# A change to a kernel

A Trainium2 kernel in raw Bass for eight cores. Each change is traced through the code before it is run; then its result is given, and at the end why.

## The inputs

From the reference program:

~~~python
D_MODEL = 1024
BATCH = 2
SEQ = 8192
DEPTH = 1
HEAD_DIM = 64
N_HEADS = (D_MODEL // 2) // HEAD_DIM
N_KV_HEADS = max(1, N_HEADS // 4)
GROUP = N_HEADS // N_KV_HEADS
ATTN_WIDTH = N_HEADS * HEAD_DIM
KV_WIDTH = N_KV_HEADS * HEAD_DIM
WINDOW = 128
BLOCK = 128
POOL_WINDOWS = (2, 4, 8, 16)
N_POOL_GROUPS = len(POOL_WINDOWS)
POOL_WIDTH = D_MODEL // 2
POOL_GROUP_DIM = POOL_WIDTH // N_POOL_GROUPS
D_FF = 4 * D_MODEL
IN_WIDTH = POOL_WIDTH + ATTN_WIDTH + 2 * KV_WIDTH + 2 * D_MODEL
RMS_EPS = 1e-5
NEG_INF = -1e30
ALIBI_SLOPES = np.array([2.0 ** (-8.0 * (h + 1) / N_HEADS) for h in range(N_HEADS)], dtype=np.float32)
kernel_name = "hybrid_pool_swa_gated_block"
def setup_inputs(seed: int = 0) -> dict:
    key = jax.random.key(seed)
    ks = jax.random.split(key, 16)
    f32 = jnp.float32
    nrm = lambda k, shape, fan_in: jax.random.normal(k, shape, f32) * (fan_in ** -0.5)
    return {
        "x": jax.random.normal(ks[0], (BATCH, SEQ, D_MODEL), f32),
        "norm_mix": 1.0 + 0.1 * jax.random.normal(ks[1], (DEPTH, D_MODEL), f32),
        "w_in": nrm(ks[2], (DEPTH, D_MODEL, IN_WIDTH), D_MODEL),
        "pool_w": nrm(ks[3], (DEPTH, N_POOL_GROUPS, POOL_GROUP_DIM, POOL_GROUP_DIM), POOL_GROUP_DIM),
        "pool_b": 0.02 * jax.random.normal(ks[4], (DEPTH, N_POOL_GROUPS, POOL_GROUP_DIM), f32),
        "pool_scale": 1.0 + 0.1 * jax.random.normal(ks[5], (DEPTH, POOL_WIDTH), f32),
        "attn_sinks": 0.5 * jax.random.normal(ks[6], (DEPTH, N_HEADS), f32),
        "p_pool": nrm(ks[7], (DEPTH, POOL_WIDTH, D_MODEL), POOL_WIDTH),
        "p_attn": nrm(ks[8], (DEPTH, ATTN_WIDTH, D_MODEL), ATTN_WIDTH),
        "w_out": nrm(ks[9], (DEPTH, D_MODEL, D_MODEL), D_MODEL),
        "norm_mlp": 1.0 + 0.1 * jax.random.normal(ks[10], (DEPTH, D_MODEL), f32),
        "w_up": nrm(ks[11], (DEPTH, D_MODEL, D_FF), D_MODEL),
        "w_down": nrm(ks[12], (DEPTH, D_FF, D_MODEL), D_FF),
        "norm_final": 1.0 + 0.1 * jax.random.normal(ks[13], (D_MODEL,), f32),
    }
~~~

## The kernel

This version passes the check below. Parts that the changes do not touch are left out, as marked.

~~~python
import numpy as np
from contextlib import ExitStack
import concourse.bass as bass
import concourse.mybir as mybir
from concourse.bass_utils import run_bass_kernel_spmd
F32 = mybir.dt.float32
BF16 = mybir.dt.bfloat16
ALU = mybir.AluOpType
AF = mybir.ActivationFunctionType
AX = mybir.AxisListType
NCORES = 8
D = 1024
T = 2048
NT = 16
DFF = 4096
EPS = 1e-5
SLOPES = [2.0 ** (-(h + 1)) for h in range(8)]
POOLW = (2, 4, 8, 16)
NCST = 96
ARENA_F32 = 53000
RING = 4
AHEAD = 7
TILES = [1, 2, 3, 4, 0] + list(range(5, 17))
TPOS = {k: p for p, k in enumerate(TILES)}
def slots():
    for k in (1, 2, 3, 4):
        yield ("x", k, 0)
    for s in range(4):
        line = [("v", s, 0), ("k", s, 0)]
        for c in range(4):
            line += [("q", s, c), ("p", s, c)]
        if s == 0:
            w = [("w", g, h) for g in range(4) for h in range(2)]
            line = line[:3] + w[:2] + [("q", 0, 1), ("p", 0, 0)] + w[2:4] + [("q", 0, 2), ("x", 0, 0), ("p", 0, 1)]
            line += w[4:6] + [("x", 5, 0), ("q", 0, 3), ("p", 0, 2), ("x", 6, 0)] + w[6:] + [("halo", 0, 0), ("p", 0, 3)]
            line += [("x", 7, 0), ("halop", 0, 0), ("x", 8, 0)]
        if 0 < s < 3:
            gap = len(line) // 4
            for n in range(4):
                line.insert(1 + n * (gap + 1), ("x", 4 * s + 5 + n, 0))
        yield from line
    for u in range(-AHEAD, 32):
        if u >= 0:
            yield ("ga", u // 8, u % 8)
            yield ("ma", u // 8, u % 8)
        if u + AHEAD < 32:
            yield ("gp", (u + AHEAD) // 8, (u + AHEAD) % 8)
            yield ("mp", (u + AHEAD) // 8, (u + AHEAD) % 8)
SLOTS = list(slots())
NS = len(SLOTS)
AT = {u: n for n, u in enumerate(SLOTS)}
COST = {"x": 0.5, "k": 1.75, "v": 1.8, "q": 1.75, "p": 1.75, "halo": 0.9, "halop": 0.9,
        "w": 0.3, "gp": 1.75, "ga": 1.75, "mp": 0.88, "ma": 0.88}
START = [0.0]
for kind, _, _ in SLOTS:
    START.append(START[-1] + COST[kind])
def slot_at(t):
    return min(NS - 1, sum(b <= t for b in START[1:]))
X_SQUARE, X_FACTOR, X_SCALE = ({k: slot_at(START[AT["x", k, 0]] - lead) for k in TILES[4:]}
                               for lead in (6.0, 4.2, 2.4))
BY_ACT = range(9, 17)
LAGS = (0.0, 0.5, 3.3, 6.5, 8.8, 11.5)
UNIT_LAGS = (0, 0, 2, 5, 7, 9)
DEEP = 14.0
GATES = [n for n, u in enumerate(SLOTS) if u[0] in ("gp", "mp", "ga", "ma")]
def half_block_slots():
    first = START[AT["halo", 0, 0] + 1]
    step = (START[AT["ma", 0, 0]] - DEEP - first) / 7
    later = (START[AT["ma", 3, 0]] - START[AT["ma", 0, 0]]) / 24
    out = []
    t = first
    for i in range(32):
        if i < 9:
            out.append([slot_at(t + lag) for lag in LAGS])
        else:
            u = i - 3
# ... lines 77 to 80 left out
HALF = half_block_slots()
SC_AT, BI_AT, EX_AT, NO_AT, TR_AT, PV_AT = ([[i for i in range(32) if HALF[i][f] == n] for n in range(NS)]
                                            for f in range(6))
def nth_sum(s, g, k):
    return 10 * s + g * (g + 1) // 2 + k
LAST_SUM = [(s, g) if k == g else None for s in range(4) for g in range(4) for k in range(g + 1)]
# ... lines 87 to 99 left out
SUMS_AT, MADE_AT, CARRIED_AT = pooling_slots()
assert all(CARRIED_AT[s, g] < AT["p", s + 1, g] for s in range(3) for g in range(4)), (CARRIED_AT, AT)
def build_program():
    nc = bass.Bass("TRN2", target_bir_lowering=False)
    def din(name, shape):
        return nc.dram_tensor(name, list(shape), F32, kind="ExternalInput").ap()
    x_d = din("x", [T, D])
    xh_d = din("xh", [128, D])
    wb_d = din("wb", [128, 6, 1024])
    wpt_d = din("wpt", [128, 4, 1024])
    gp_d = din("wgp", [128, 8, 1024])
    ga_d = din("wga", [128, 8, 1024])
    pp_d = din("wpp", [128, 8, 512])
    pa_d = din("wpa", [128, 8, 512])
    pool_w_d = din("pool_w", [4, 128, 128])
    w_out_d = din("w_out", [D, D])
    w_up_d = din("w_up", [D, DFF])
    w_dn_d = din("w_down", [DFF, D])
    cst_d = din("cst", [128, NCST])
    gf_d = din("gfb", [128, D])
    ident_d = din("ident", [128, 128])
    dm_d = din("dm", [128, 512])
    y_d = nc.dram_tensor("y", [T, D], F32, kind="ExternalOutput").ap()
    stack = ExitStack()
    arena = stack.enter_context(nc.sbuf_tensor("arena", [128, ARENA_F32], F32))
    psum = stack.enter_context(nc.psum_tensor("psum", [128, 4096], F32))
    def sb(off_bytes, nelem, dt):
        nb = nelem * (4 if dt == F32 else 2)
        assert off_bytes % 4 == 0 and nb % 4 == 0 and off_bytes + nb <= ARENA_F32 * 4, (off_bytes, nb)
        v = arena[:, off_bytes // 4:(off_bytes + nb) // 4]
        return v if dt == F32 else v.bitcast(dt)
    def bank(b):
        return psum[:, b * 512:(b + 1) * 512]
    def bank_bf(b):
        return bank(b).bitcast(BF16)
# ... lines 135 to 141 left out
    UTX = sb(UTX0, 20 * 1024, BF16).rearrange("p (t c k) -> p t c k", t=20, c=8)
    WGP = sb(WG0, 8 * 1024, BF16).rearrange("p (m c k) -> p m c k", m=8, c=8)
    WGA = sb(WG0 + 16384, 8 * 1024, BF16).rearrange("p (m c k) -> p m c k", m=8, c=8)
    WPP = sb(WG0 + 32768, 8 * 512, BF16).rearrange("p (m c k) -> p m c k", m=8, c=4)
    WPA = sb(WG0 + 40960, 8 * 512, BF16).rearrange("p (m c k) -> p m c k", m=8, c=4)
    WB = sb(WB0, 10 * 1024, BF16).rearrange("p (m c k) -> p m c k", m=10, c=8)
    WOUT = sb(WB0, 8 * 1024, BF16).rearrange("p (c n) -> p c n", c=8)
    SQF = sb(WB0 + 16384, 1024, BF16)
    QT = sb(QT0, 4 * 2048, BF16).rearrange("p (g n) -> p g n", g=4)
    PMT = sb(PMT0, 4 * 2048, BF16).rearrange("p (g n) -> p g n", g=4)
    HT = [sb(HB0 + 4096 * i, 1024, F32) for i in range(16)]
    ASB = [sb(HB0 + 4096 * i, 1024, F32).rearrange("p (h k) -> p h k", h=4) for i in range(2)]
    APN = [sb(HB0 + 8192 + 2048 * i, 1024, BF16).rearrange("p (h k) -> p h k", h=4) for i in range(2)]
    APT = [sb(HB0 + 12288 + 2048 * i, 1024, BF16).rearrange("p (g c n) -> p g c n", g=2, c=2) for i in range(2)]
    BIAS = sb(HB0 + 16384, 2048, BF16).rearrange("p (j n) -> p j n", j=2)
    KT = sb(HB0 + 20480, 2176, BF16)
    V = sb(HB0 + 24832, 17 * 128, BF16).rearrange("p (t k) -> p t k", t=17)
    UP = [sb(HB0 + 29184 + 2112 * g, 528, F32) for g in range(4)]
    SS = [sb(HB0 + 37632 + 2112 * i, 528, F32) for i in range(3)]
    DT = sb(HB0 + 43968, 512, F32)
    PW = sb(HB0 + 46016, 512, BF16).rearrange("p (g k) -> p g k", g=4)
    SQJ = sb(HB0 + 47040, 1024, BF16)
    XS = [sb(HB0 + 49152 + 4096 * i, 1024, F32) for i in range(3)] + [sb(WG0 + 32768 + 4096 * i, 1024, F32) for i in range(4)]
    WPT = PMT[:, :, 1024:2048]
    WARM = sb(PMT0, 640, BF16)
    XB = [sb(HB0 + 61440 + 2048 * i, 1024, BF16) for i in range(2)]
    TGP = [sb(HB0 + 49152 + 2048 * i, 512, F32) for i in range(8)]
    TGA = [sb(WB0 + 16384 + 2048 * i, 512, F32) for i in range(2)]
    BIASZ = sb(UTX0, 2048, BF16).rearrange("p (j n) -> p j n", j=2)
    DM = sb(UTX0 + 4096, 512, F32).rearrange("p (z n) -> p z n", z=2)
    XF = [sb(UTX0 + 32768 + 2048 * i, 1024, BF16) for i in range(2)]
    RL = [sb(UTX0 + 36864 + 2048 * i, 512, F32) for i in range(2)]
    STG = [dict(up=sb(base, 8 * 1024, BF16).rearrange("p (c n) -> p c n", c=8),
                dn=sb(base + 16384, 8 * 1024, BF16).rearrange("p (c n) -> p c n", c=8)) for base in (WG0, QT0)]
    A2T = [sb(WG0 + 32768 + i * 8192, 8 * 512, BF16).rearrange("p (c n) -> p c n", c=8) for i in range(2)]
    GF = sb(WB0, 1024, F32)
    OUTT = [sb(WB0 + 4096 + i * 4096, 1024, F32) for i in range(2)]
    IDENT = sb(PER0, 128, BF16)
    CST = sb(PER0 + 256, NCST, F32)
    G1, G2 = CST[:, 0:8], CST[:, 8:16]
    PB, PSC, SINK = CST[:, 16:20], CST[:, 20:24], CST[:, 24:32]
    INVC = CST[:, 32:96].rearrange("p (g k) -> p g k", g=4)
    STAT = sb(PER0 + 256 + 4 * NCST, 256, F32)
    st_ss = [STAT[:, i:i + 1] for i in range(4)]
    st_s2 = [STAT[:, 96 + i:97 + i] for i in range(4)]
    st_rs = [STAT[:, 4 + i:5 + i] for i in range(4)]
    NHALF = STAT[:, 8:9]
    PBS = STAT[:, 12:16]
    st_fix = [STAT[:, 16 + 16 * i:32 + 16 * i] for i in range(2)]
    st_nm = [STAT[:, 48 + 4 * i:52 + 4 * i] for i in range(4)]
    st_rsum = [STAT[:, 64 + 4 * i:68 + 4 * i] for i in range(4)]
    st_rd = [STAT[:, 80 + 4 * i:84 + 4 * i] for i in range(4)]
    w_up_v = w_up_d.rearrange("(c p) n -> p c n", p=128)
    w_dn_v = w_dn_d.rearrange("(c p) n -> p c n", p=128)
    y_v = y_d.rearrange("(t p) d -> t p d", p=128)
    def sem(name):
        return stack.enter_context(nc.semaphore(name))
    d_ident, d_cst, d_dm, d_pw, d_wout, d_gf = (sem("d_" + n) for n in ("ident", "cst", "dm", "pw", "wout", "gf"))
    d_x = [sem("d_x%d" % i) for i in range(7)]
    d_wb = [sem("d_wb%d" % c) for c in range(6)]
    d_wp = [sem("d_wp%d" % g) for g in range(4)]
    d_gp, d_ga, d_mp, d_ma = ([sem("d_%s%d" % (n, i)) for i in range(2)] for n in ("gp", "ga", "mp", "ma"))
# ... lines 204 to 209 left out
    x_squared, x_eps, x_rs, x_scaled = (sem("x_" + n) for n in ("squared", "eps", "rs", "scaled"))
# ... lines 211 to 221 left out
    def wait_full(eng, kind, s, c=0):
        n = AT[kind, s, c]
        eng.wait_ge(full[n % RING], n // RING + 1)
    def wait_out(eng, kind, s, c=0):
        n = AT[kind, s, c]
        eng.wait_ge(out[n % RING], n // RING + 1)
    def unit(s, m):
        return s * 8 + m
    def x_landed(eng, p):
        eng.wait_ge(d_x[p % 7], 16 * (p // 7 + 1))
    def u_cols(s, dc):
        return UTX[:, 4 + 4 * s:8 + 4 * s, dc, :]
    with nc.Block() as block:
        @block.tensor
        def _(pe):
            def dense(o, lhs, rhs, n):
                for dc in range(n):
                    ins = pe.matmul(o, lhs(dc), rhs(dc), start=(dc == 0), stop=(dc == n - 1))
                return ins
            def turn(xb, b):
                pt = bank_bf(b).rearrange("p (c k) -> p c k", c=8)
                for cc in range(8):
                    ins = pe.transpose(pt[:, cc, :], xb[:, cc * 128:(cc + 1) * 128], IDENT)
                return ins
            def scores(i):
# ... lines 247 to 249 left out
                if i == 0:
                    wait_out(pe, "halo", 0)
                else:
                    pe.wait_ge(sc_out, i)
# ... lines 254 to 259 left out
            def probs(i):
                apn = APN[i % 2]
                pt = bank_bf(6).rearrange("p (g c n) -> p g c n", g=2, c=2)
                pe.wait_ge(normed, i + 1)
                if i:
                    pe.wait_ge(pt_out, i)
                for h in range(4):
                    for kc in range(2):
                        ins = pe.transpose(pt[:, h // 2, kc, h % 2 * 128:h % 2 * 128 + 128],
                                           apn[:, h, kc * 128:(kc + 1) * 128], IDENT)
                ins.then_inc(pt_full, 1)
            def values(i):
                b, apt = i // 2, APT[i % 2]
                pe.wait_ge(pt_out, i + 1)
                if i:
                    pe.wait_ge(o_out, i)
                for kc in range(2):
                    for g in range(2):
                        ins = pe.matmul(bank(7)[g * 64:(g + 1) * 64, 0:256], V[:, b + kc, g * 64:(g + 1) * 64],
                                        apt[:, g, kc, :], start=(kc == 0), stop=(kc == 1))
                ins.then_inc(o_full, 1)
            def first_values(j):
                wait_out(pe, "x", j + 1)
                if j == 0:
                    pe.wait_ge(d_wb[1], 16)
                return dense(bank(AT["v", 0, 0] % RING)[:, j * 128:(j + 1) * 128],
                             lambda dc: UTX[:, 4 + j, dc, :], lambda dc: WB[:, 1, dc, :], 8)
            def keep_warm(n):
                for _ in range(n):
                    pe.matmul(bank(7), WARM[:, 0:128], WARM[:, 128:640], start=True, stop=True)
            pe.wait_ge(started, 2)
            keep_warm(24)
            for n, (kind, s, c) in enumerate(SLOTS):
# ... lines 293 to 295 left out
                    scores(i)
                for i in TR_AT[n]:
                    probs(i)
                o = bank(n % RING)
                if kind == "x":
                    if s == 1:
                        pe.wait_ge(d_ident, 16)
                    pe.wait_ge(x_scaled, TPOS[s] + 1)
                elif kind in "kv" and s != 0:
                    wait_out(pe, "x", 4 * s + 4)
                if s == 0 and kind in "kq":
                    pe.wait_ge(d_wb[0 if kind == "k" else 2 + c], 16)
                elif s == 0 and kind == "p":
                    for h in range(2):
                        wait_out(pe, "w", c, h)
                elif kind == "w":
                    if s == 0 and c == 0:
                        pe.wait_ge(d_pw, 16)
                    pe.wait_ge(d_wp[s], 16)
                elif kind == "halo":
                    wait_out(pe, "x", 0)
                elif kind == "halop":
# ... lines 318 to 375 left out
            def turn_h(t):
                pe.wait_ge(h_scaled, t + 1)
                if t >= 2:
                    pe.wait_ge(u2_out, t - 1)
                turn(XF[t % 2], 6 + t % 2).then_inc(h_turned, 1)
# ... lines 381 to 385 left out
            for t in range(NT):
                for hh in range(2):
                    if t >= 3:
                        pe.wait_ge(h_mid, 2 * (t - 3) + hh + 1)
                    dense(bank(2 * (t % 3) + hh), lambda j: UTX[:, t, j, :],
                          lambda j: WOUT[:, j, hh * 512:(hh + 1) * 512], 8).then_inc(wo_full, 1)
                if t == 2:
                    pe.wait_ge(pt_out, 32)
# ... lines 394 to 396 left out
            def up(sg, s):
# ... lines 398 to 405 left out
                for fc in range(8):
# ... lines 407 to 409 left out
                    dense(bank(fc % 4), lambda dc: buf["up"][:, dc, fc * 128:(fc + 1) * 128],
                          lambda dc: UTX[:, 4 * s:4 + 4 * s, dc, :], 8).then_inc(up_full, 1)
                    if q == 0 and fc == 0:
                        turn_h(14)
                    if q == 0 and fc == 3:
                        turn_h(15)
            def down(sg, s):
# ... lines 417 to 424 left out
                for ti in range(4):
                    for hh in range(2):
                        nd = 8 * q + 2 * ti + hh
                        if nd >= 4:
                            pe.wait_ge(h_added, nd - 3)
                        dense(bank(4 + nd % 4), lambda fc: a2[:, fc, ti * 128:(ti + 1) * 128],
                              lambda fc: buf["dn"][:, fc, hh * 512:(hh + 1) * 512], 8).then_inc(dn_full, 1)
            for q in range(17):
                if q < 16:
                    up(q // 4, q % 4)
                if q >= 1:
                    down((q - 1) // 4, (q - 1) % 4)
        @block.scalar
        def _(act):
            def square(k):
                p = TPOS[k]
                x_landed(act, p)
                if p:
                    act.wait_ge(x_squared, p)
                act.activation(SQJ, XS[p % 7], AF.Square, scale=1.0 / 32.0,
                               accum_out=st_ss[p % 4]).then_inc(x_squared, 1)
            def scale_x(k):
                p = TPOS[k]
                act.wait_ge(x_rs, p + 1)
                act.wait_ge(x_scaled, p)
                wait_full(act, "x", TILES[p - 2])
                act.activation(XB[p % 2], XS[p % 7], AF.Copy, scale=st_rs[p % 4]).then_inc(x_scaled, 1)
            def exps(i):
                asb, nm, rs = ASB[i % 2], st_nm[i % 4], st_rsum[i % 4]
                act.wait_ge(nmax, i + 1)
                for h in range(4):
                    ins = act.activation(asb[:, h, :], asb[:, h, :], AF.Exp, bias=nm[:, h:h + 1],
                                         accum_out=rs[:, h:h + 1])
                ins.then_inc(expd, 1)
            def probs_out(i):
                act.wait_ge(pt_full, i + 1)
                if i >= 2:
                    act.wait_ge(o_full, i - 1)
                act.copy(APT[i % 2], bank_bf(6).rearrange("p (g c n) -> p g c n", g=2, c=2)).then_inc(pt_out, 1)
            def values_out(i):
                b, j = i // 2, i % 2
                act.wait_ge(o_full, i + 1)
                act.copy(QT[:, 2 * j:2 * j + 2, b * 128:(b + 1) * 128],
                         bank(7)[:, 0:256].rearrange("p (c k) -> p c k", c=2)).then_inc(o_out, 1)
            for k in (2, 4):
                act.dma_start(out=XS[TPOS[k]], in_=x_d[(k - 1) * 128:k * 128, :]).then_inc(d_x[TPOS[k]], 16)
            act.wait_ge(started, 1)
            act.activation(st_s2[0], NHALF, AF.Exp).then_inc(warmed, 1)
            for k in TILES[:4]:
                square(k)
            for n, (kind, s, c) in enumerate(SLOTS):
                for k in TILES[4:]:
                    if X_SCALE[k] == n and k in BY_ACT:
                        scale_x(k)
                    if X_SQUARE[k] == n:
                        square(k)
                for i in PV_AT[n]:
# ... lines 482 to 491 left out
                elif kind == "q":
                    act.activation(QT[:, c, 512 * s:512 * s + 512], o, AF.Copy, scale=0.125).then_inc(done, 1)
                elif kind == "v":
                    act.copy(V[:, 1 + 4 * s:5 + 4 * s, :], o.rearrange("p (t k) -> p t k", t=4)).then_inc(done, 1)
# ... lines 496 to 498 left out
                elif kind == "p":
                    if s:
                        act.wait_ge(carried, 4 * (s - 1) + c + 1)
                    elif c == 0:
                        act.wait_ge(d_cst, 16)
                    act.activation(UP[c][:, 16:528], o, AF.Copy, scale=PSC[:, c:c + 1]).then_inc(done, 1)
                elif kind == "w" and c == 0:
                    wait_full(act, kind, s, c)
                    act.copy(WB[:, 6 + s, 0:4, :], o.rearrange("p (c k) -> p c k", c=4)).then_inc(done, 1)
                elif kind == "gp":
                    if s:
                        act.wait_ge(mixed, unit(s, c) - 7)
                    act.activation(TGP[c], o, AF.Tanh, scale=0.5).then_inc(done, 1)
                elif kind == "ga":
                    if unit(s, c) >= 2:
                        act.wait_ge(mixed, unit(s, c) - 1)
                    act.activation(TGA[c % 2], o, AF.Tanh, scale=0.5).then_inc(done, 1)
            for t in range(NT + 1):
                if t >= 1:
                    act.wait_ge(h_rs, t)
                    if t >= 3:
                        act.wait_ge(h_turned, t - 2)
                    act.activation(XF[(t - 1) % 2], HT[t - 1], AF.Copy, scale=st_rs[(t - 1) % 4]).then_inc(h_scaled, 1)
                if t < NT:
                    act.wait_ge(h_mid, 2 * t + 2)
                    if t:
                        act.wait_ge(h_squared, t)
                    act.activation(SQF, HT[t], AF.Square, scale=1.0 / 32.0,
                                   accum_out=st_ss[t % 4]).then_inc(h_squared, 1)
            for q in range(17):
                if q < 16:
                    for fc in range(8):
                        nu = 8 * q + fc
                        act.wait_ge(up_full, nu + 1)
                        if nu >= 2:
                            act.wait_ge(sq_odd if fc % 2 else sq_even, nu // 2)
                        act.activation(RL[fc % 2], bank(fc % 4), AF.Relu).then_inc(relu_done, 1)
                if q > 12:
                    for ti in range(4):
                        t = 4 * (q - 13) + ti
                        for hh in range(2):
                            act.wait_ge(h_added, 8 * (q - 1) + 2 * ti + hh + 1)
                            if t or hh:
                                act.wait_ge(y_squared, 2 * t + hh)
                            act.activation(SQF[:, 0:512], HT[t][:, hh * 512:hh * 512 + 512], AF.Square, scale=1.0 / 32.0,
                                           accum_out=(st_s2 if hh else st_ss)[t % 4]).then_inc(y_squared, 1)
        @block.vector
        def _(dve):
            def x_scale(k):
                p = TPOS[k]
                dve.wait_ge(x_rs, p + 1)
                if p >= 2:
                    wait_full(dve, "x", TILES[p - 2])
                dve.tensor_scalar(XB[p % 2], XS[p % 7], st_rs[p % 4], None, ALU.mult).then_inc(x_scaled, 1)
            def x_turned(k):
                n = AT["x", k, 0]
                if k == 1:
                    dve.wait_ge(d_cst, 16)
                wait_full(dve, "x", k)
                dve.tensor_tensor(UTX[:, 3 + k, :, :], bank_bf(n % RING).rearrange("p (c k) -> p c k", c=8),
                                  G1.unsqueeze(2).to_broadcast([128, 8, 128]), ALU.mult).then_inc(out[n % RING], 1)
            def bias_table(z):
                bt = BIASZ if z else BIAS
                for j in range(2):
                    for h in range(4):
                        head = (h // 2) * 4 + 2 * j + h % 2
                        ins = dve.tensor_scalar(bt[:, j, h * 256:(h + 1) * 256], DM[:, z, :], -SLOPES[head], None,
                                                ALU.mult)
                ins.then_inc(tables, 1)
            def bias(i):
                b, j = i // 2, i % 2
                bt, asb, nm = BIASZ if b == 0 else BIAS, ASB[i % 2], st_nm[i % 4]
                dve.wait_ge(sc_full, i + 1)
                if i == 0:
                    dve.wait_ge(tables, 2)
                heads = psum[:, 4 * 512:6 * 512].rearrange("p (h k) -> p h k", h=4)
                table = bt[:, j, :].rearrange("p (h k) -> p h k", h=4)
                dve.tensor_tensor(asb[:, :, 1:256], heads[:, :, 1:256], table[:, :, 1:256], ALU.add).then_inc(sc_out, 1)
                dve.wait_ge(sc_out, i + 1)
                dve.wait_ge(sunk, i + 1)
                dve.tensor_reduce(nm, asb, AX.X, ALU.max, negate=True).then_inc(nmax, 1)
            def norm(i):
                asb, apn, rs, rd = ASB[i % 2], APN[i % 2], st_rsum[i % 4], st_rd[i % 4]
                dve.wait_ge(expd, i + 1)
                dve.reciprocal(rd, rs).then_inc(rsum_inv, 1)
                if i >= 2:
                    dve.wait_ge(pt_full, i - 1)
                dve.wait_ge(rsum_inv, i + 1)
                for h in range(4):
                    ins = dve.tensor_scalar(apn[:, h, 1:256], asb[:, h, 1:256], rd[:, h:h + 1], None, ALU.mult)
                ins.then_inc(normed, 1)
            def pooled(s, g):
# ... lines 591 to 594 left out
                if n:
                    dve.wait_ge(d_biased, n)
                dve.scalar_tensor_tensor(d_t, cur[:, 16:528], 1.0 / w, up[:, 16:528], ALU.mult,
                                         ALU.subtract).then_inc(d_made, 1)
                if s == 0:
                    fx = st_fix[g % 2]
                    dve.tensor_tensor(fx, cur[:, 16:32], INVC[:, g, :], ALU.mult).then_inc(d_fixed, 1)
                    dve.wait_ge(d_fixed, 2 * g + 1)
                    dve.wait_ge(d_made, g + 1)
                    dve.tensor_tensor(d_t[:, 0:16], fx, up[:, 16:32], ALU.subtract).then_inc(d_fixed, 1)
                    dve.wait_ge(d_fixed, 2 * g + 2)
                    dve.wait_ge(started, 4)
                dve.wait_ge(d_made, n + 1)
                dve.tensor_scalar(PMT[:, g, s * 512:(s + 1) * 512], d_t, PBS[:, g:g + 1], None,
                                  ALU.add).then_inc(d_biased, 1)
            dve.memset(NHALF, -0.5).then_inc(started, 1)
            dve.memset(WARM, 0.0).then_inc(started, 1)
            for i in range(2):
                dve.memset(APN[i][:, :, 0], 0.0)
            x_scale(1)
            x_scale(2)
            for n, (kind, s, c) in enumerate(SLOTS):
                for k in TILES[4:]:
                    if X_SCALE[k] == n and k not in BY_ACT:
                        x_scale(k)
                if kind == "q" and (s, c) == (0, 0):
                    dve.wait_ge(d_dm, 16)
                    bias_table(1)
                    dve.wait_ge(d_cst, 16)
                    dve.tensor_tensor(PBS, PB, PSC, ALU.mult).then_inc(started, 2)
                elif kind == "p" and (s, c) == (0, 0):
                    bias_table(0)
                for i in NO_AT[n]:
                    norm(i)
                for i in BI_AT[n]:
                    bias(i)
                o, done = bank(n % RING), out[n % RING]
                if kind == "x":
                    x_turned(s)
                    if n < 2:
                        x_scale(n + 3)
                elif kind == "halop":
                    wait_full(dve, kind, s)
                    for g in range(4):
# ... lines 639 to 644 left out
                elif kind in ("mp", "ma"):
                    tg = TGP[c] if kind == "mp" else TGA[c % 2]
                    wait_out(dve, "gp" if kind == "mp" else "ga", s, c)
                    wait_full(dve, kind, s, c)
                    dve.scalar_tensor_tensor(tg, tg, 1.0, o, ALU.add, ALU.mult).then_inc(done, 1)
                for s_, g in MADE_AT:
                    if MADE_AT[s_, g] == n:
                        pooled(s_, g)
            def stats(t, squared, eps):
                dve.wait_ge(squared, t + 1)
                dve.tensor_scalar(st_ss[t % 4], st_ss[t % 4], EPS, None, ALU.add).then_inc(eps, 1)
            def turned_h(t):
                dve.wait_ge(h_turned, t + 1)
                dve.tensor_tensor(UTX[:, t, :, :], bank_bf(6 + t % 2).rearrange("p (c k) -> p c k", c=8),
                                  G2.unsqueeze(2).to_broadcast([128, 8, 128]), ALU.mult).then_inc(u2_out, 1)
            for t in range(NT):
                dve.wait_ge(d_h[t], 16)
                for hh in range(2):
                    hv = HT[t][:, hh * 512:(hh + 1) * 512]
                    dve.wait_ge(wo_full, 2 * t + hh + 1)
                    dve.scalar_tensor_tensor(hv, bank(2 * (t % 3) + hh), 0.5, hv, ALU.mult, ALU.add).then_inc(h_mid, 1)
                if t >= 2:
                    turned_h(t - 2)
                stats(t, h_squared, h_eps)
            def y_stats(t):
                dve.wait_ge(y_squared, 2 * t + 2)
                dve.tensor_scalar(st_ss[t % 4], st_ss[t % 4], EPS, st_s2[t % 4], ALU.add, ALU.add).then_inc(y_eps, 1)
            def final(t):
                dve.wait_ge(y_rs, t + 1)
                if t == 0:
                    dve.wait_ge(d_gf, 16)
                if t >= 2:
                    dve.wait_ge(d_out[t % 2], 16 * (t // 2))
                dve.scalar_tensor_tensor(OUTT[t % 2], HT[t], st_rs[t % 4], GF, ALU.mult, ALU.mult).then_inc(y_made, 1)
            for q in range(17):
                if q < 16:
                    for fc in range(8):
# ... lines 682 to 686 left out
                        if fc % 2 == 0:
                            dve.wait_ge(relu_done, nu + 1)
                            dve.tensor_tensor(A2T[q % 2][:, fc, :], RL[0], RL[0], ALU.mult).then_inc(sq_even, 1)
                if q >= 1:
                    for ti in range(4):
                        t = 4 * ((q - 1) % 4) + ti
                        for hh in range(2):
                            nd = 8 * (q - 1) + 2 * ti + hh
                            hv = HT[t][:, hh * 512:(hh + 1) * 512]
                            dve.wait_ge(dn_full, nd + 1)
                            dve.tensor_tensor(hv, bank(4 + nd % 4), hv, ALU.add).then_inc(h_added, 1)
                        if q > 12:
                            if t >= 1:
# ... lines 700 to 703 left out
            final(14)
            final(15)
        @block.gpsimd
        def _(pool):
            def rsqrt(p):
                pool.wait_ge(x_squared, p + 1)
                pool.tensor_scalar(st_ss[p % 4], st_ss[p % 4], EPS, None, ALU.add).then_inc(x_eps, 1)
                pool.wait_ge(x_eps, p + 1)
                pool.tensor_tensor(st_rs[p % 4], st_ss[p % 4], NHALF, ALU.pow).then_inc(x_rs, 1)
            def rsqrt_after(p, eps, done):
                pool.wait_ge(eps, p + 1)
                pool.tensor_tensor(st_rs[p % 4], st_ss[p % 4], NHALF, ALU.pow).then_inc(done, 1)
            def load_wb(c):
                pool.dma_start(out=WB[:, c, :, :].rearrange("p c k -> p (c k)"),
                               in_=wb_d[:, c, :]).then_inc(d_wb[c], 16)
            def load_wp(g):
                pool.dma_start(out=WPT[:, g, :], in_=wpt_d[:, g, :]).then_inc(d_wp[g], 16)
            def load_gate(w, src, m, landed):
                pool.dma_start(out=w[:, m:m + 4].rearrange("p m c k -> p m (c k)"),
                               in_=src[:, m:m + 4, :]).then_inc(landed[m // 4], 16)
            def load_stage(sg):
                buf = STG[sg % 2]
                pool.dma_start(out=buf["up"], in_=w_up_v[:, :, sg * 1024:(sg + 1) * 1024]).then_inc(d_up[sg % 2], 16)
                pool.dma_start(out=buf["dn"], in_=w_dn_v[:, sg * 8:(sg + 1) * 8, :]).then_inc(d_dn[sg % 2], 16)
            def add_up(s, g, k):
                n = nth_sum(s, g, k)
                up, out_, prev = UP[g], SS[n % 3], SS[(n - 1) % 3]
                if k == 0:
                    wait_out(pool, "p", s, g)
                    if s == 0 and g == 0:
                        wait_out(pool, "halop", 0)
                if n:
                    pool.wait_ge(summed, n)
# ... lines 737 to 744 left out
                pool.tensor_tensor(out_[:, lo:528], cur[:, lo:528], cur[:, lo - sh:528 - sh],
                                   ALU.add).then_inc(summed, 1)
            def sinks(i):
                if i >= 2:
                    pool.wait_ge(normed, i - 1)
                else:
                    pool.wait_ge(d_cst, 16)
                pool.tensor_copy(ASB[i % 2][:, :, 0], SINK[:, 4 * (i % 2):4 * (i % 2) + 4]).then_inc(sunk, 1)
            def carry(s, g):
                pool.wait_ge(d_made, 4 * s + g + 1)
                if s == 0:
                    pool.wait_ge(d_fixed, 2 * g + 2)
                pool.tensor_copy(UP[g][:, 0:16], UP[g][:, 512:528]).then_inc(carried, 1)
            pool.dma_start(out=IDENT, in_=ident_d).then_inc(d_ident, 16)
            rsqrt(0)
            x_landed(pool, 1)
            load_wb(1)
            load_wb(0)
            rsqrt(1)
            load_wb(2)
            pool.dma_start(out=PW, in_=pool_w_d.rearrange("g c d -> c g d")).then_inc(d_pw, 16)
            load_wp(0)
            rsqrt(2)
            load_wb(3)
            load_wp(1)
            rsqrt(3)
            load_wb(4)
            load_wp(2)
            load_wb(5)
            load_wp(3)
            sinks(0)
            sinks(1)
            for n, (kind, s, c) in enumerate(SLOTS):
                for i in TR_AT[n]:
                    if i < 30:
                        sinks(i + 2)
                for k in TILES[4:]:
                    if X_FACTOR[k] == n:
                        rsqrt(TPOS[k])
                if n == AT["p", 0, 3]:
                    load_gate(WGP, gp_d, 0, d_gp)
                elif n == AT["p", 1, 0]:
                    load_gate(WGP, gp_d, 4, d_gp)
                    load_gate(WGA, ga_d, 0, d_ga)
                elif n == AT["p", 2, 0]:
                    load_gate(WGA, ga_d, 4, d_ga)
                elif n == AT["k", 3, 0]:
                    pool.wait_ge(x_scaled, 17)
                    for m in (0, 4):
                        load_gate(WPP, pp_d, m, d_mp)
                    for m in (0, 4):
                        load_gate(WPA, pa_d, m, d_ma)
                if kind == "ma":
                    wait_out(pool, kind, s, c)
                    pool.tensor_tensor(UTX[:, 4 * s:4 * s + 4, c, :], TGP[c].rearrange("p (t k) -> p t k", t=4),
                                       TGA[c % 2].rearrange("p (t k) -> p t k", t=4), ALU.add).then_inc(mixed, 1)
                for s_, g in CARRIED_AT:
                    if s_ < 3 and CARRIED_AT[s_, g] == n:
# ... lines 803 to 813 left out
            for q in range(17):
                if q < 16:
                    for fc in range(1, 8, 2):
                        pool.wait_ge(relu_done, 8 * q + fc + 1)
                        pool.tensor_tensor(A2T[q % 2][:, fc, :], RL[1], RL[1], ALU.mult).then_inc(sq_odd, 1)
                if q > 12:
                    for t in range(max(0, 4 * (q - 13) - 1), 4 * (q - 13) + 3):
# ... lines 821 to 826 left out
        def _(sp):
            def x_load(k):
                p = TPOS[k]
                if p >= 7:
                    sp.wait_ge(x_scaled, p - 6)
                sp.dma_start(out=XS[p % 7], in_=xh_d if k == 0 else x_d[(k - 1) * 128:k * 128, :]).then_inc(d_x[p % 7], 16)
            x_load(1)
            x_load(3)
            sp.dma_start(out=CST, in_=cst_d).then_inc(d_cst, 16)
            sp.dma_start(out=DM, in_=dm_d.rearrange("p (z n) -> p z n", z=2)).then_inc(d_dm, 16)
            for k, landed in ((0, d_wb[1]), (5, d_wb[0]), (6, d_wb[2]), (7, d_wp[0]), (8, d_wb[3])):
                sp.wait_ge(landed, 16)
                x_load(k)
            for k in range(9, 17):
                x_load(k)
            sp.wait_ge(o_out, 32)
            sp.wait_ge(d_biased, 16)
            for t in range(NT):
                if t == 12:
                    sp.wait_ge(mixed, 32)
                sp.dma_start(out=HT[t], in_=x_d[t * 128:(t + 1) * 128, :]).then_inc(d_h[t], 16)
            sp.wait_ge(h_mid, 32)
            sp.dma_start(out=GF, in_=gf_d).then_inc(d_gf, 16)
            for t in range(NT):
                sp.wait_ge(y_made, t + 1)
                sp.dma_start(out=y_v[t], in_=OUTT[t % 2]).then_inc(d_out[t % 2], 16)
            for i in range(2):
                sp.wait_ge(d_out[i], 16 * (NT // 2))
    stack.close()
    return nc
_CACHE = {}
# ... lines 858 to 865 left out
    ident = np.eye(128, dtype=np.float32)
# ... lines 867 to 886 left out
def make_in_maps(x, norm_mix, w_in, pool_w, pool_b, pool_scale, attn_sinks, p_pool, p_attn,
# ... lines 888 to 891 left out
    dm, dm0, ident, inv_mid, inv_first = _consts()
    def cols(a, nc_):
        k = a.shape[0] // 128
        return a.reshape(k, 128, nc_, 128).transpose(1, 2, 0, 3).reshape(128, nc_, k * 128)
# ... lines 896 to 904 left out
    cst[:, 20:24] = rows(pool_scale[0], 4)
    cst[:, 24:32] = sinks[None, :]
    shared = {
        "wb": f(cols(wb, 6)), "wgp": f(cols(w[:, 1280:2304], 8)), "wga": f(cols(w[:, 2304:3328], 8)),
        "wpp": f(cols(f(p_pool[0]), 8)), "wpa": f(cols(pa, 8)),
        "pool_w": f(pool_w[0]), "wpt": f(w[:, 0:512].T.reshape(4, 128, D).transpose(1, 0, 2)),
        "w_out": f(w_out[0]), "w_up": f(w_up[0]), "w_down": f(w_down[0]),
        "gfb": f(np.broadcast_to(np.asarray(norm_final)[None, :], (128, D))),
        "ident": ident,
    }
    in_maps = []
    for i in range(NCORES):
        b, ch = i // 4, i % 4
        m = dict(shared)
        m["x"] = f(x[b, ch * T:(ch + 1) * T])
        cc = cst.copy()
        if ch == 0:
            m["xh"] = np.zeros((128, D), np.float32)
            m["dm"] = f(np.concatenate([dm, dm0], axis=1))
            cc[:, 32:96] = inv_first
        else:
            m["xh"] = f(x[b, ch * T - 128:ch * T])
            m["dm"] = f(np.concatenate([dm, dm], axis=1))
# ... lines 928 to 932 left out
~~~

## The check

Each version is built for the chip and then run in the instruction-level simulator with its race detector on. The run must end, and the outputs must be finite and agree with the reference within bounds. A version can fail by a data race, a semaphore race, a deadlock, NaN or inf, wrong values, a read of memory that it has not written, or a refusal by the build. The simulator fills memory that was never written with NaN and refuses most reads of bytes that still belong to an earlier tile. The race detector takes semaphore waits and drains, with what follows from them, as order. Queue order serves between TensorE's matmuls and transposes, except in the row-tile case below; on another engine it does not order a compute instruction's write after an earlier compute instruction's read, whatever the distance. It also counts as data races, when nothing orders them, two engines on one PSUM bank and 32-partition quadrant, reads included; two matmuls from different row tiles of one tiling mode into one bank and quadrant; and two Pool instructions in which different Q7 cores both read or both write the same 16 partitions, the cores being counted from each operand's start partition. A wait on an engine's compute instruction covers its earlier compute instructions. Most reads of SBUF or PSUM bytes last written under another tensor's name are refused, padding included.

## Change 1, to the kernel above

~~~diff
--- before.py
+++ after.py
@@ -20,25 +20,24 @@
 ARENA_F32 = 53000
 RING = 4
 AHEAD = 7
-TILES = [1, 2, 3, 4, 0] + list(range(5, 17))
+TILES = [1, 2, 3, 4, 5, 6, 7, 8, 0] + list(range(9, 17))
 TPOS = {k: p for p, k in enumerate(TILES)}
 def slots():
-    for k in (1, 2, 3, 4):
-        yield ("x", k, 0)
-    for s in range(4):
-        line = [("v", s, 0), ("k", s, 0)]
-        for c in range(4):
-            line += [("q", s, c), ("p", s, c)]
-        if s == 0:
-            w = [("w", g, h) for g in range(4) for h in range(2)]
-            line = line[:3] + w[:2] + [("q", 0, 1), ("p", 0, 0)] + w[2:4] + [("q", 0, 2), ("x", 0, 0), ("p", 0, 1)]
-            line += w[4:6] + [("x", 5, 0), ("q", 0, 3), ("p", 0, 2), ("x", 6, 0)] + w[6:] + [("halo", 0, 0), ("p", 0, 3)]
-            line += [("x", 7, 0), ("halop", 0, 0), ("x", 8, 0)]
-        if 0 < s < 3:
-            gap = len(line) // 4
-            for n in range(4):
-                line.insert(1 + n * (gap + 1), ("x", 4 * s + 5 + n, 0))
-        yield from line
+    x = lambda *ks: [("x", k, 0) for k in ks]
+    yield from x(1, 2, 3, 4)
+    yield from [("v", 0, 0), ("k", 0, 0)] + x(5, 6, 7, 8) + [("v", 1, 0), ("k", 1, 0)]
+    yield from [("q", 0, 0), ("q", 1, 0), ("q", 0, 1), ("q", 1, 1), ("q", 0, 2)] + x(0)
+    w = [[("w", g, h) for h in range(2)] for g in range(4)]
+    yield from [("q", 1, 2), ("q", 0, 3), ("halo", 0, 0)] + w[0] + [("q", 1, 3)] + w[1] + x(9) + [("p", 0, 0)]
+    yield from w[2] + x(10) + [("p", 0, 1)] + w[3] + x(11) + [("p", 0, 2), ("halop", 0, 0)] + x(12) + [("p", 0, 3)]
+    for s in (2, 3):
+        yield ("v", s, 0)
+        for c in range(5):
+            yield ("q", s, c - 1) if c else ("k", s, 0)
+            if c:
+                yield ("p", s - 1, c - 1)
+            if s == 2 and c < 4:
+                yield ("x", 13 + c, 0)
     for u in range(-AHEAD, 32):
         if u >= 0:
             yield ("ga", u // 8, u % 8)
@@ -46,6 +45,8 @@
         if u + AHEAD < 32:
             yield ("gp", (u + AHEAD) // 8, (u + AHEAD) % 8)
             yield ("mp", (u + AHEAD) // 8, (u + AHEAD) % 8)
+        if u + AHEAD in (0, 2, 4, 6):
+            yield ("p", 3, (u + AHEAD) // 2)
 SLOTS = list(slots())
 NS = len(SLOTS)
 AT = {u: n for n, u in enumerate(SLOTS)}
@@ -56,9 +57,10 @@
     START.append(START[-1] + COST[kind])
 def slot_at(t):
     return min(NS - 1, sum(b <= t for b in START[1:]))
-X_SQUARE, X_FACTOR, X_SCALE = ({k: slot_at(START[AT["x", k, 0]] - lead) for k in TILES[4:]}
-                               for lead in (6.0, 4.2, 2.4))
-BY_ACT = range(9, 17)
+X_SQUARE, X_FACTOR, X_SCALE = (
+    {k: slot_at(START[AT["x", k, 0]] - (first if 5 <= k <= 8 else lead)) for k in TILES[4:]}
+    for first, lead in ((3.0, 6.0), (0.0, 4.2), (0.9, 2.4)))
+BY_ACT = [6, 8] + list(range(9, 17))
 LAGS = (0.0, 0.5, 3.3, 6.5, 8.8, 11.5)
 UNIT_LAGS = (0, 0, 2, 5, 7, 9)
 DEEP = 14.0
@@ -117,7 +119,6 @@
     w_dn_d = din("w_down", [DFF, D])
     cst_d = din("cst", [128, NCST])
     gf_d = din("gfb", [128, D])
-    ident_d = din("ident", [128, 128])
     dm_d = din("dm", [128, 512])
     y_d = nc.dram_tensor("y", [T, D], F32, kind="ExternalOutput").ap()
     stack = ExitStack()
@@ -299,7 +300,7 @@
                 o = bank(n % RING)
                 if kind == "x":
                     if s == 1:
-                        pe.wait_ge(d_ident, 16)
+                        pe.wait_ge(d_ident, 1)
                     pe.wait_ge(x_scaled, TPOS[s] + 1)
                 elif kind in "kv" and s != 0:
                     wait_out(pe, "x", 4 * s + 4)
@@ -439,6 +440,8 @@
             def square(k):
                 p = TPOS[k]
                 x_landed(act, p)
+                if p >= 4:
+                    act.wait_ge(x_rs, p - 3)
                 if p:
                     act.wait_ge(x_squared, p)
                 act.activation(SQJ, XS[p % 7], AF.Square, scale=1.0 / 32.0,
@@ -466,8 +469,6 @@
                 act.wait_ge(o_full, i + 1)
                 act.copy(QT[:, 2 * j:2 * j + 2, b * 128:(b + 1) * 128],
                          bank(7)[:, 0:256].rearrange("p (c k) -> p c k", c=2)).then_inc(o_out, 1)
-            for k in (2, 4):
-                act.dma_start(out=XS[TPOS[k]], in_=x_d[(k - 1) * 128:k * 128, :]).then_inc(d_x[TPOS[k]], 16)
             act.wait_ge(started, 1)
             act.activation(st_s2[0], NHALF, AF.Exp).then_inc(warmed, 1)
             for k in TILES[:4]:
@@ -547,6 +548,8 @@
             def x_scale(k):
                 p = TPOS[k]
                 dve.wait_ge(x_rs, p + 1)
+                if p and TILES[p - 1] in BY_ACT:
+                    dve.wait_ge(x_scaled, p)
                 if p >= 2:
                     wait_full(dve, "x", TILES[p - 2])
                 dve.tensor_scalar(XB[p % 2], XS[p % 7], st_rs[p % 4], None, ALU.mult).then_inc(x_scaled, 1)
@@ -603,12 +606,13 @@
                     dve.wait_ge(d_made, g + 1)
                     dve.tensor_tensor(d_t[:, 0:16], fx, up[:, 16:32], ALU.subtract).then_inc(d_fixed, 1)
                     dve.wait_ge(d_fixed, 2 * g + 2)
-                    dve.wait_ge(started, 4)
+                    dve.wait_ge(started, 5)
                 dve.wait_ge(d_made, n + 1)
                 dve.tensor_scalar(PMT[:, g, s * 512:(s + 1) * 512], d_t, PBS[:, g:g + 1], None,
                                   ALU.add).then_inc(d_biased, 1)
             dve.memset(NHALF, -0.5).then_inc(started, 1)
             dve.memset(WARM, 0.0).then_inc(started, 1)
+            dve.memset(IDENT, 1.0).then_inc(started, 1)
             for i in range(2):
                 dve.memset(APN[i][:, :, 0], 0.0)
             x_scale(1)
@@ -617,12 +621,12 @@
                 for k in TILES[4:]:
                     if X_SCALE[k] == n and k not in BY_ACT:
                         x_scale(k)
-                if kind == "q" and (s, c) == (0, 0):
+                if kind == "q" and (s, c) == (1, 0):
                     dve.wait_ge(d_dm, 16)
                     bias_table(1)
                     dve.wait_ge(d_cst, 16)
                     dve.tensor_tensor(PBS, PB, PSC, ALU.mult).then_inc(started, 2)
-                elif kind == "p" and (s, c) == (0, 0):
+                elif kind == "q" and (s, c) == (1, 1):
                     bias_table(0)
                 for i in NO_AT[n]:
                     norm(i)
@@ -755,22 +759,28 @@
                 if s == 0:
                     pool.wait_ge(d_fixed, 2 * g + 2)
                 pool.tensor_copy(UP[g][:, 0:16], UP[g][:, 512:528]).then_inc(carried, 1)
-            pool.dma_start(out=IDENT, in_=ident_d).then_inc(d_ident, 16)
+            pool.wait_ge(started, 3)
+            pool.affine_select(IDENT, IDENT, pattern=[[1, 128]], compare_op=ALU.is_equal, fill=0.0, base=0,
+                               channel_multiplier=-1).then_inc(d_ident, 1)
             rsqrt(0)
             x_landed(pool, 1)
             load_wb(1)
             load_wb(0)
             rsqrt(1)
             load_wb(2)
+            rsqrt(2)
+            load_wb(3)
+            rsqrt(3)
+            load_wb(4)
+            rsqrt(4)
+            load_wb(5)
+            rsqrt(5)
             pool.dma_start(out=PW, in_=pool_w_d.rearrange("g c d -> c g d")).then_inc(d_pw, 16)
             load_wp(0)
-            rsqrt(2)
-            load_wb(3)
+            rsqrt(6)
             load_wp(1)
-            rsqrt(3)
-            load_wb(4)
+            rsqrt(7)
             load_wp(2)
-            load_wb(5)
             load_wp(3)
             sinks(0)
             sinks(1)
@@ -778,12 +788,12 @@
                 for i in TR_AT[n]:
                     if i < 30:
                         sinks(i + 2)
-                for k in TILES[4:]:
+                for k in TILES[8:]:
                     if X_FACTOR[k] == n:
                         rsqrt(TPOS[k])
-                if n == AT["p", 0, 3]:
+                if n == AT["k", 2, 0]:
                     load_gate(WGP, gp_d, 0, d_gp)
-                elif n == AT["p", 1, 0]:
+                elif n == AT["p", 1, 1]:
                     load_gate(WGP, gp_d, 4, d_gp)
                     load_gate(WGA, ga_d, 0, d_ga)
                 elif n == AT["p", 2, 0]:
@@ -830,13 +840,12 @@
                 if p >= 7:
                     sp.wait_ge(x_scaled, p - 6)
                 sp.dma_start(out=XS[p % 7], in_=xh_d if k == 0 else x_d[(k - 1) * 128:k * 128, :]).then_inc(d_x[p % 7], 16)
-            x_load(1)
-            x_load(3)
+            for k in TILES[:3]:
+                x_load(k)
             sp.dma_start(out=CST, in_=cst_d).then_inc(d_cst, 16)
+            for k in TILES[3:9]:
+                x_load(k)
             sp.dma_start(out=DM, in_=dm_d.rearrange("p (z n) -> p z n", z=2)).then_inc(d_dm, 16)
-            for k, landed in ((0, d_wb[1]), (5, d_wb[0]), (6, d_wb[2]), (7, d_wp[0]), (8, d_wb[3])):
-                sp.wait_ge(landed, 16)
-                x_load(k)
             for k in range(9, 17):
                 x_load(k)
             sp.wait_ge(o_out, 32)
@@ -910,7 +919,6 @@
         "pool_w": f(pool_w[0]), "wpt": f(w[:, 0:512].T.reshape(4, 128, D).transpose(1, 0, 2)),
         "w_out": f(w_out[0]), "w_up": f(w_up[0]), "w_down": f(w_down[0]),
         "gfb": f(np.broadcast_to(np.asarray(norm_final)[None, :], (128, D))),
-        "ident": ident,
     }
     in_maps = []
     for i in range(NCORES):
~~~

### Trace

1. The hunks in order.
 - `TILES`: tiles 5 to 8 move to positions p=4..7 and tile 0 to p=8. This changes `XS[p % 7]`, `XB[p % 2]`, `st_ss[p % 4]` and `st_rs[p % 4]` for each of tiles 5 to 8, and `XS[p % 7]` for tile 0.
 - `slots()`: new slot order, and ("p",3,c) moves among the gates. Banks 0-3 and `full`/`out` follow.
 - `X_SQUARE`, `X_FACTOR`, `X_SCALE`: leads 3.0, 0.0, 0.9 for tiles 5-8. `BY_ACT` gains 6 and 8.
 - `ident_d` goes. PE waits `d_ident` at 1.
 - `square`: waits `x_rs` at p-3 for p >= 4.
 - Scalar loads of tiles 2 and 4 go.
 - `x_scale`: waits `x_scaled` after an Act predecessor.
 - `started`: threshold 5, and a third memset on IDENT.
 - Bias tables move to slots (q,1,0) and (q,1,1).
 - Pool: `affine_select`, and a prologue running to `rsqrt(7)`. Gate loads move.
 - SP: new load order. The host drops "ident".

2. Slot numbers: 0-3 are x1..x4, 4 v0, 5 k0, 6-9 x5..x8, 10 v1, 11 k1, 12 q00, 13 q10, 14 q01, 15 q11, 16 q02, 17 x0, 18 q12, 19 q03, 20 halo. Later come p00 27, w30 32, w31 33, halop 36, x12 37, p03 38, v2 39, x16 50, v3 53, k3 54. START: slot 4 at 2.0, slot 5 at 3.8, x5 at 5.55, x6 6.05, x7 6.55, x8 7.05. X_SQUARE: 2.55, 3.05 and 3.55 all give slot 4, and 4.05 gives slot 5. X_SCALE: tiles 5 and 6 at slot 5, 7 at slot 6, 8 at slot 7.

3. IDENT. DVE writes ones (`started` 3), and Pool waits `started` 3. `affine_select` keeps elements where column minus partition equals 0 and fills 0 elsewhere, which is an identity. Both operands are SBUF, which Pool may access. PE's `d_ident` wait at 1 matches the single increment. `started` runs 1, 2, 3, then 5 with PBS, so the wait at 5 is met. The removed "ident" input has no printed reader left.

4. Could the mixed x_scaled increments let a wait pass early? p=0..4 are DVE in queue order. p=5 is Act, which waits `x_scaled` 5. p=6 is DVE: `TILES[5]` is 6, in BY_ACT, so it waits 6. p=7 is Act and waits 7; p=8 is DVE and waits 8; p=9 is Act and waits 9; the last, p=16, waits 16. The chain is serial.

5. Does the new order cycle? At slot 5 Act's `scale_x(6)` needs `x_rs` 6, hence Pool `rsqrt(5)`, hence `square(6)`, already issued at slot 4. It also needs `x_scaled` 5, which DVE gives at slot 5. `square(8)` comes after it, and Pool's `rsqrt(7)` follows `rsqrt(5)`. DVE at slot 6 scales tile 7, waiting for x5 full (slot 6, bank 2, freed by x3). At slot 7 Act waits for x6 full. SP's p=7 load waits `x_scaled` 1 and p=8 waits 2. No printed cycle appears.

6. `XS` and `d_x`. A load at p waits `x_scaled` p-6, so its previous occupant is scaled and squared. Could Pool's `x_landed(pool, 1)` be met by the second DMA on `d_x[1]`? That DMA (p=8) needs `x_scaled` 2, which needs `rsqrt(1)`, issued after that very wait. It is ordered.

7. `st_ss` reuse. `square` at p=4 overwrites `st_ss[0]`, last used by `rsqrt(0)`. The new `act.wait_ge(x_rs, p - 3)` waits `x_rs` 1, so that pair closes. At p=7 it waits 4.

8. `st_rs` reuse: the same four-deep ring, now with a reader on DVE. Readers: `dve.tensor_scalar(XB[p % 2], XS[p % 7], st_rs[p % 4], ...)` for p=0 reads `st_rs[0]`. Next writer: Pool's `rsqrt(4)`, `pool.tensor_tensor(st_rs[p % 4], st_ss[p % 4], NHALF, ALU.pow)`, writes `st_rs[0]`. Does anything make `rsqrt(4)` follow the read of p=0?
 - Pool waits `x_squared` 5 and `x_eps` 5. It has no `x_scaled` wait before slot 54; its earlier waits are `started` 3, `d_x[1]` 16 and lower counts of these two.
 - `x_squared` 5 is `square(5)` on Act: `x_landed` for p=4, `x_rs` 1, `x_squared` 4. `x_rs` 1 is Pool's own increment; it lets the DVE read start and says nothing of its end.
 - The load of p=4 on SP has no wait: `if p >= 7` is false, and the loads before it are p=0..3 and CST.
 - Act issues `square(5)` at the head of slot 4, before slot 4's own v copy. Act's lines 482 to 491 are left out, so whether slots 0-3 make Act wait on an x slot is not printed. The printed code gives evacuation of x slots to DVE (`x_turned`), and Act's printed branches cover q, v, p, w, gp and ga.
 - DMA loads of WB on Pool carry no wait.

 So the printed lines show no path from DVE's read of `st_rs[0]` to Pool's write of it. The cross-engine rule in the Trainium skill's architecture overview is that engines run in parallel and are joined only through semaphores. None joins these two.

9. The neighbours. `rsqrt(5)` writes `st_rs[1]` after `square(6)`, also at the head of slot 4, waiting `x_rs` 2; DVE's p=1 read is equally unordered. `rsqrt(6)` after `square(7)` is the same with `st_rs[2]` and p=2. For `rsqrt(7)`, SP's p=7 load waits only `x_scaled` 1, but `square(8)` follows Act's `scale_x(6)`, which waits `x_scaled` 5, so p=3 is covered. For p=8, `rsqrt(8)` follows `square(0)` at slot 13, well after `scale_x(8)` waited `x_scaled` 7; covered.

10. Did the old order hide this? There p=4 was tile 0, squared with lead 6.0 before a slot well past v0 and k0. Act's copy of v waits for its matmuls, and those need all four x tiles transposed, hence scaled. The shorter lead of 3.0 moves the square ahead of that wait and removes the edge.

11. Other places, briefly. halop (36) now precedes p03 (38), which carries the `w` waits for group 3. The halop branch's own wait is in a left-out line, so it stays undecided. `scores(0)` lands near slot 21, two slots after q03; its q waits are left out. `pooling_slots` decides MADE_AT and is left out; its printed assert covers only the carries. p(3,c) reads UTX 16-19, which `mixed` (at most 15) never writes. The gate loads write WG0 up to 32768, clear of XS. WPP and WPA still wait `x_scaled` 17.

12. Weighing. The waits on `x_scaled`, IDENT, `st_ss`, `XS` and the slot order hold up in print. The unordered pair of step 8, with two more in step 9, arises near the start and does not depend on timing for a detector that takes semaphore waits and drains, with what follows from them, as order. It is expected to be reported first, as a data race between Pool's write and Vector's read of `st_rs`. The remaining doubt is the left-out Act lines.

Verdict before the run: it fails with a data race (chance of passing: 9 in 100).

### Result

The version failed with a data race.

~~~text
RaceCondition: Single-core race (core 0)
WRITE(arena) without proper synchronization with prior op READ(arena) which is DVE instruction #6, but this WRITE is only synchronized with DVE instructions through #3.
Prior Instruction I-6503 : DVE TensorScalarPtr out=[dt.bfloat16@arena_set+102400:[[106000, 128], [1, 1024]]] in=[dt.float32@arena_set+48128:[[53000, 128], [1, 1024]], dt.float32@arena_set+52388:[[53000, 128], [1, 1]]] op0=AluOpType.mult reverse0=False op1=AluOpType.bypass reverse1=False apply_transpose=False is_tensor_scalar_addr=False is_scalar_tensor_tensor=False is_tensor_tensor_scan=False negate_second_output=False  update:S[x_scaled]++1
Current Instruction I-7936 :  PL TensorTensor out=[dt.float32@arena_set+52388:[[53000, 128], [1, 1]]] in=[dt.float32@arena_set+52384:[[53000, 128], [1, 1]], dt.float32@arena_set+52392:[[53000, 128], [1, 1]]] op=AluOpType.pow  update:S[x_rs]++1
~~~

## Trying a fix

Step 8 found it: 52384, 52388 and 52392 are `st_ss[0]`, `st_rs[0]` and `NHALF`. DVE #6, after five memsets, is `x_scale(1)`; Pool's write is `rsqrt(4)`, covered only through #3 by `started` 3. Waiting for `x_scaled` p-3 also mends step 9's positions 5 and 6.

~~~diff
--- before.py
+++ after.py
@@ -714,4 +714,6 @@
                 pool.tensor_scalar(st_ss[p % 4], st_ss[p % 4], EPS, None, ALU.add).then_inc(x_eps, 1)
                 pool.wait_ge(x_eps, p + 1)
+                if p >= 4:
+                    pool.wait_ge(x_scaled, p - 3)
                 pool.tensor_tensor(st_rs[p % 4], st_ss[p % 4], NHALF, ALU.pow).then_inc(x_rs, 1)
             def rsqrt_after(p, eps, done):
~~~

Count p-3 covers the scale of position p-4, the last reader of that `st_rs` slot. In the prologue counts 1 to 4 need `x_rs` up to 4 and the turns of tiles 1 and 2, neither of which needs a later Pool load, so no cycle appears. Later waits concern scales in earlier slots. The main doubt is a hidden second fault: `halop` now precedes ("p", 0, 3), which waits for the last `w`, and its own wait is not printed. Chance of passing: 73 in 100.

The patched version passed the check.

The run confirms that `x_scaled` p-3, placed before the power, closes the race and brings no deadlock; the patched version was not run on a chip. The patch cures the fault and keeps the whole change. It gives up Pool's freedom to run ahead: `rsqrt(4)` to `rsqrt(6)`, and the weight loads behind them, now wait for scales. From p=7 on, the wait repeats order that step 9 already found or that Scalar's chain gives. The forecast's doubt about `halop` did not come true.

## Why change 1 failed

A slot of a ring may be rewritten only after its last reader has ended, and the count that let the reader start does not show that. The Trainium skill's architecture overview says engines join only through semaphores and calls unsynchronised access a real hazard, so a chip is exposed too. A late Vector read would scale tile 1 wrongly; not run.

In the passing kernel p=4 is squared at slot 8, behind Scalar's v copy of slot 4. That copy's wait is left out, but the copy likely waits for matmuls that need all four tiles scaled.

The trace in hindsight. The forecast was right, and step 8 decided it. Step 10's last sentence is false: a shorter lead places a square later, and with x5 starting at 5.55 the old lead of 6.0 would have put it at slot 0. The new order, with p=4 as tile 5 at slot 6 in place of tile 0 at slot 14, moves the square ahead of the v copy. Steps 8 and 10 leaned on the left-out Scalar lines; the message confirms that slots 0-3 gave no later edge from Vector. Step 9's p=5 and p=6 pairs are not named by the message and no run tested them alone. The patched version keeps the slot order, so step 11's open points on halop and `scores(0)` are settled for the check, and IDENT and the `x_scaled` chain too.

To carry over. When a change moves a producer earlier or a reader later in a schedule, recheck each ring whose slots are rewritten: the write must be ordered after the end of every read of the old value, not merely after the count that let those reads start.
